# A change to a kernel

A Trainium2 kernel in Tile for eight cores. Each change is traced through the code before it is run; then its result is given, and at the end why.

## The inputs

From the reference program:

~~~python
D_MODEL = 1024
BATCH = 1
SEQ = 256
DEPTH = 2
GRID_W = 64
HEAD_DIM = 64
QUERY_BLOCK = 128
ROPE_THETA = 500000.0
ROPE_FRACTION = 4
LN_EPS = 1e-5
NA_HEADS = 4
NA_ROWS = 8
NA_COLS = 16
DIFF_HEADS = 4
DIFF_QK_DIM = 32
DIFF_V_DIM = 2 * DIFF_QK_DIM
POOL_WINDOWS = (2, 4, 8, 16)
POOL_GROUP = 64
POOL_WIDTH = len(POOL_WINDOWS) * POOL_GROUP
DIL_HEADS = 4
DIL_PATTERNS = ((128, 1), (512, 4), (2048, 16))
N_BRANCHES = 4
BRANCH_WIDTH = 256
COLS_NA = 3 * NA_HEADS * HEAD_DIM
COLS_DIFF = 2 * DIFF_HEADS * 2 * DIFF_QK_DIM + DIFF_HEADS * DIFF_V_DIM
COLS_POOL = POOL_WIDTH
COLS_DIL = len(DIL_PATTERNS) * 3 * DIL_HEADS * HEAD_DIM
COLS_GATE = N_BRANCHES * D_MODEL
IN_SPLITS = (COLS_NA, COLS_NA + COLS_DIFF, COLS_NA + COLS_DIFF + COLS_POOL,
             COLS_NA + COLS_DIFF + COLS_POOL + COLS_DIL)
IN_COLS = IN_SPLITS[-1] + COLS_GATE
N_GROUPS = 4
EXPERTS_PER_GROUP = 8
N_EXPERTS = N_GROUPS * EXPERTS_PER_GROUP
TOP_K = 2
D_EXPERT = 512
MOE_BLOCK = 128
def setup_float32(seed: int = 0) -> dict:
    key = jax.random.key(0)
    ks = jax.random.split(key, 23)
    def nrm(k, shape, scale):
        return jax.random.normal(k, shape, jnp.float32) * scale
    L = DEPTH
    return {
        'x': nrm(ks[0], (BATCH, SEQ, D_MODEL), 1.0),
        'emb_ln_g': 1.0 + nrm(ks[1], (D_MODEL,), 0.02),
        'emb_ln_b': nrm(ks[2], (D_MODEL,), 0.02),
        'w_in': nrm(ks[3], (L, D_MODEL, IN_COLS), D_MODEL ** -0.5),
        'b_gate': nrm(ks[4], (L, COLS_GATE), 0.02),
        'na_rpb': nrm(ks[5], (L, NA_HEADS, 2 * NA_ROWS - 1, 2 * NA_COLS - 1), 0.1),
        'diff_lam': nrm(ks[6], (L, 4, DIFF_QK_DIM), 0.1),
        'diff_subln_g': 1.0 + nrm(ks[7], (L, DIFF_V_DIM), 0.02),
        'pool_w': nrm(ks[8], (L, len(POOL_WINDOWS), POOL_GROUP, POOL_GROUP), POOL_GROUP ** -0.5),
        'pool_scale': 1.0 + nrm(ks[9], (L, POOL_WIDTH), 0.02),
        'w_branch': nrm(ks[10], (L, N_BRANCHES, BRANCH_WIDTH, D_MODEL), BETA * BRANCH_WIDTH ** -0.5),
        'w_out': nrm(ks[11], (L, D_MODEL, D_MODEL), BETA * D_MODEL ** -0.5),
        'ln1_g': 1.0 + nrm(ks[12], (L, D_MODEL), 0.02),
        'ln1_b': nrm(ks[13], (L, D_MODEL), 0.02),
        'router_group_w': nrm(ks[14], (L, D_MODEL, N_GROUPS), D_MODEL ** -0.5),
        'router_group_b': nrm(ks[15], (L, N_GROUPS), 0.01),
        'router_expert_w': nrm(ks[16], (L, D_MODEL, N_EXPERTS), D_MODEL ** -0.5),
        'router_expert_b': nrm(ks[17], (L, N_EXPERTS), 0.01),
        'expert_w_gate': nrm(ks[18], (L, N_EXPERTS, D_MODEL, D_EXPERT), D_MODEL ** -0.5),
        'expert_w_up': nrm(ks[19], (L, N_EXPERTS, D_MODEL, D_EXPERT), BETA * D_MODEL ** -0.5),
        'expert_w_down': nrm(ks[20], (L, N_EXPERTS, D_EXPERT, D_MODEL), BETA * D_EXPERT ** -0.5),
        'ln2_g': 1.0 + nrm(ks[21], (L, D_MODEL), 0.02),
        'ln2_b': nrm(ks[22], (L, D_MODEL), 0.02),
    }
def setup_float32(seed=0):
    import zlib
    import numpy as np
    out = dict(_drawn_inputs(seed))
    spreads = {}
    factors = {'b_gate': 8.0,
     'na_rpb': 25.1,
     'diff_lam': 8.0,
     'diff_subln_g': 29.196,
     'pool_scale': 26.596,
     'router_group_b': 47.977,
     'router_expert_b': 31.385}
    for name, (base, spread) in spreads.items():
        noise = np.random.default_rng([zlib.crc32(name.encode()), seed]).standard_normal(out[name].shape)
        drawn = base * np.exp(spread * noise) if base else spread * noise
        out[name] = jnp.asarray(drawn.astype(out[name].dtype))
    for name, factor in factors.items():
        out[name] = (out[name] * factor).astype(out[name].dtype)
    return out
def setup_inputs():
    return {k: jnp.asarray(v).astype(jnp.bfloat16) for k, v in setup_float32(0).items()}
~~~

## The kernel

This version passes the check below. Parts that the changes do not touch are left out, as marked.

~~~python
import math
import numpy as np
import ml_dtypes
from concourse import mybir
import concourse.bass as bass
BF = mybir.dt.bfloat16
F32 = mybir.dt.float32
ACT = mybir.ActivationFunctionType
OP = mybir.AluOpType
AX = mybir.AxisListType
RG = [list(range(8))]
ALPHA2 = 2.0 * (4.0 ** 0.25)
EPS = 1e-5
NEG = -1e30
L = 2
CAP = 64
ENG = (mybir.EngineType.PE, mybir.EngineType.Activation, mybir.EngineType.DVE)
SLOTS = (2, 0, 1)
QUARTERS = ((0, 0, 512), (0, 512, 512), (1, 0, 512), (1, 512, 256), (1, 768, 256))
def input_shard_spec():
    all8 = ("core_a", "core_b", "hbm")
    head = ("core_b", "hbm")
# ... lines 23 to 39 left out
CF = dict(nbig=(130, 1), t=(131, 1), omt=(132, 1),
          eps=(133, 1), colT=(134, 2), colO=(136, 1), teps=(157, 2), nomt=(159, 1), c123=(160, 3), scale=(144, 3), nscale=(147, 3), mhalf=(150, 1), epsp=(151, 4))
NF = 163
def _lam_init(l):
    return 0.8 - 0.6 * math.exp(-0.3 * l)
def _consts():
# ... lines 46 to 49 left out
    def put(arr, tab, c, name, val):
        o, n = tab[name]
        arr[c, :val.shape[0], o:o + n] = val.reshape(val.shape[0], n)
    eye = np.eye(128, dtype=np.float32)
    tok = np.arange(256)
    def rope_rows(dim, rot, scale_pos):
        half = rot // 2
        inv = np.exp(np.arange(half, dtype=np.float64) * (-2.0 * math.log(500000.0) / rot))
        ang = scale_pos.astype(np.float64)[:, None] * inv[None, :]
        cs, sn = np.cos(ang).T, np.sin(ang).T
        C = np.ones((dim, 256)); S = np.zeros((dim, 256)); partner = np.arange(dim)
        C[:half] = cs; C[half:rot] = cs
        S[:half] = -sn; S[half:rot] = sn
        partner[:half] = np.arange(half) + half
        partner[half:rot] = np.arange(half)
        return C, S, partner
    for c in range(8):
# ... lines 67 to 75 left out
        for slot in range(3):
# ... lines 77 to 80 left out
            else:
                c1, s1, p1 = rope_rows(32, 8, tok)
                C = np.zeros((64, 256)); S = np.zeros((64, 256))
# ... lines 84 to 102 left out
        if t == 0:
# ... lines 104 to 106 left out
            mask[2][(d % 16) != 0] = NEG
        else:
            col = tok % 64
            st = np.clip(col - 8, 0, 48)
# ... lines 111 to 117 left out
        PM = np.zeros((256, 256), np.float32)
# ... lines 119 to 125 left out
        put(b0, CB0, 0, "iota", np.tile(np.arange(64, dtype=np.float32), (128, 1)))
        pp = np.arange(128)
        one = np.ones((128, 1), np.float32)
        sc = np.float32(64 ** -0.5)
        sc = np.array([[sc, sc, sc] if t == 0 else [sc, 32 ** -0.5, 32 ** -0.5]], np.float32)
        put(cf, CF, c, "scale", one * sc)
        put(cf, CF, c, "nscale", -one * sc)
        put(cf, CF, c, "mhalf", one * -0.5)
        put(cf, CF, c, "epsp", one * np.array([[0, EPS, 0, 4 * EPS]], np.float32))
        put(cf, CF, c, "nbig", one * (NEG if t else 0.0))
        put(cf, CF, c, "t", one * t)
        put(cf, CF, c, "omt", one * (1 - t))
        low = (pp >= 64).astype(np.float32)[:, None]
        put(cf, CF, c, "teps", one * np.array([[t / 64.0, EPS if t else 1.0]], np.float32))
        put(cf, CF, c, "eps", np.where((low > 0) & (t == 1), EPS, 1.0).astype(np.float32))
        put(cf, CF, c, "colT", np.concatenate([low * t * (1 - _lam_init(l)) for l in range(L)], 1))
# ... lines 142 to 145 left out
def kernel(tc, ins, outs):
    nc = tc.nc
    out = outs[0]
    V, S, G, T = nc.vector, nc.scalar, nc.gpsimd, nc.tensor
# ... lines 150 to 157 left out
    with tc.sbuf_pool(name="c", bufs=1) as cp, tc.sbuf_pool(name="w", bufs=1) as wp, \
            tc.sbuf_pool(name="a", bufs=1) as ap_, tc.psum_pool(name="ps", bufs=1) as ps:
        nbank = [0]
        def pk(i, dt=F32):
            nbank[0] += 1
            return ps.tile([128, 512 if dt == F32 else 1024], dt, name=f"k{i}_{nbank[0]}", tag=f"k{i}", bufs=1)
        def warm(kb, n, w=512):
            t = pk(kb)
            for _ in range(n):
                T.matmul(t[:, 0:w], cst0[:, 0:128], cst0[:, 0:w], start=True, stop=True)
        cnt = [0]
        def sb(shape, dt, tag, bufs=1):
            cnt[0] += 1
            return ap_.tile(shape, dt, name=f"{tag}_{cnt[0]}", tag=tag, bufs=bufs)
        xt = cp.tile([128, 256], BF, name="xt")
        nc.sync.dma_start(out=xt[:], in_=bass.AP(ins["x"], 0, [[256, 4], [1024, 32], [1, 256]]))
        BLK = cp.tile([128, 128], F32, name="BLK")
        nc.scalar.dma_start(out=BLK[:], in_=d4[:, :])
        lng = cp.tile([128, 3, 2, 2, 256], BF, name="lng")
        for k, nm in enumerate(("emb_ln_g", "emb_ln_b")):
            nc.scalar.dma_start(out=lng[:, 0, 0, k], in_=bass.AP(ins[nm], 0, [[256, 4], [0, 32], [1, 256]]))
        cst0 = cp.tile([128, N0], BF, name="cst0s")
        nc.scalar.dma_start(out=cst0[:], in_=d0[:, :])
        pid = nc.sync.partition_id()
        tt_ = pid // 4
        cst3 = cp.tile([128, NF], F32, name="cst3s")
        nc.sync.dma_start(out=cst3[:], in_=d3[bass.ds(pid, 1)].rearrange("o p f -> (o p) f"))
        def F(name, i=0, n=None):
            o, w = CF[name]
            return cst3[:, o + i:o + i + (n or 1)]
        def B0(name):
            o, w = CB0[name]
            return cst0[:, o:o + w]
        paced, pending, window, queued = [], [], [4], []
        def wdma(out, in_):
            if pending:
                o, i = pending.pop(0)
                nc.sync.dma_start(out=o, in_=i)
            d = nc.sync.dma_start(out=out, in_=in_)
            if len(paced) >= window[0]:
                tc.add_manual_dep(d.ins, paced[-window[0]].ins.name,
                                  mybir.DependencyInfo(mybir.DependencyClass.Sync, mybir.DependencyReason.DATA),
                                  reason="pace")
            paced.append(d)
            return d
        w_in = ins["w_in"]
        def load_att(l, between=None):
            watt = wp.tile([128, 8, 640], BF, name=f"watt{l}", tag="watt", bufs=1)
            src = w_in[l].rearrange("(k p) c -> p k c", p=128)
            cols = []
            for slot in range(3):
                for i, base in enumerate((0, 256, 512)):
                    a = 1792 + 768 * slot + base
                    b = (0, 768, 768)[slot] + base
                    cols.append((a, b))
            pos = {0: 0, 3: 64, 1: 128, 4: 192, 6: 256, 7: 320, 2: 384, 5: 448, 8: 512}
            for i in (6, 7, 0, 3, 1, 4, 2, 5, 8):
                if i == 0 and between:
                    between()
                a, b = cols[i]
                off = nc.s_assert_within(pid * 64 + a + tt_ * (b - a - 256), 0, 8128, skip_runtime_bounds_check_because="index math")
                wdma(out=watt[:, :, pos[i]:pos[i] + 64], in_=src[:, :, bass.ds(off, 64)])
            off = nc.s_assert_within(pid * 64 + 1536 - tt_ * 256, 0, 8128, skip_runtime_bounds_check_because="index math")
            wdma(out=watt[:, :, 576:640], in_=src[:, :, bass.ds(off, 64)])
            return watt
        def within(x, hi):
            return nc.s_assert_within(x, 0, hi, skip_runtime_bounds_check_because="index math")
        n_lo = within(3 - 3 * tt_, 3)
        n_hi = within(2 - tt_, 3)
        goff = [within(7168 + pid * 256 - tt_ * 4096, 7936), within(6144 + pid * 256 - tt_ * 2048, 7936)]
        broff = [within(24 + pid * 2 - tt_ * 32, 30), within(16 + pid * 2 - tt_ * 16, 30)]
        def load_gate(l):
            wg = wp.tile([128, 8, 2, 256], BF, name=f"wgt{l}", tag="wgt", bufs=1)
            src = w_in[l].rearrange("(k p) c -> p k c", p=128)
            for half in range(2):
                for k2 in range(2):
                    wdma(out=wg[:, 4 * k2:4 * k2 + 4, half, :], in_=src[:, 4 * k2:4 * k2 + 4, bass.ds(goff[half], 256)])
            wb = wp.tile([128, 4, 256], BF, name=f"wbr{l}", tag="wbr", bufs=1)
            for half, n in ((0, n_lo), (1, n_hi)):
                wdma(out=wb[half * 64:half * 64 + 64],
                     in_=ins["w_branch"][l, bass.ds(n, 1)].rearrange("o (h p) d -> p (o h) d", p=64))
            wo = wp.tile([128, 2, 1024], BF, name=f"wo{l}", tag="wo", bufs=1)
            for k2 in range(2):
                wdma(out=wo[:, k2], in_=ins["w_out"][l, k2 * 128:k2 * 128 + 128, :])
            return wg, wb, wo
        def load_experts(l):
            for e in range(4):
                exps[l, e] = (wp.tile([128, 8, 512], BF, name=f"eg{l}{e}", tag="eg", bufs=4),
                              wp.tile([128, 8, 512], BF, name=f"eu{l}{e}", tag="eu", bufs=4),
                              wp.tile([128, 4, 1024], BF, name=f"ed{l}{e}", tag="ed", bufs=4))
            order = [(e, q, i) for e in range(4) for q in range(4) for i in (0, 1)]
            order += [(e, q, 2) for p in (0, 2) for q in range(4) for e in (p, p + 1)]
            for e, q, i in order:
                nm = ("expert_w_gate", "expert_w_up", "expert_w_down")[i]
                kk = 4 if i == 2 else 8
                src = ins[nm][l, e].rearrange("(k p) c -> p k c", p=128)
                s = slice(q * kk // 4, (q + 1) * kk // 4)
                queued.append((exps[l, e][i][:, s, :], src[:, s, :]))
        def feed(n, after=None):
            for k in range(n):
                o, i = queued.pop(0)
                d = wdma(o, i)
                if after is not None and k == 0:
                    tc.add_manual_dep(d.ins, after.ins.name,
                                      mybir.DependencyInfo(mybir.DependencyClass.Sync, mybir.DependencyReason.DATA),
                                      reason="pace")
        cst1 = cp.tile([128, N1], BF, name="cst1s")
        watt = [load_att(0, lambda: wdma(cst1[:], d1[bass.ds(pid, 1)].rearrange("o p f -> (o p) f"))), None]
        def B1(name):
            o, w = CB1[name]
            return cst1[:, o:o + w]
        rows = cp.tile([42, 128], BF, name="rows")
        G.memset(rows[:], 0.0)
        cst2 = cp.tile([128, N2], BF, name="cst2s")
        wdma(cst2[:], d2[bass.ds(pid, 1)].rearrange("o p f -> (o p) f"))
        def load_rows(start):
            for l in range(L):
                for half in range(2):
                    r0 = l * 4 + half * 2
                    start(out=rows[r0:r0 + 2, :], in_=ins["b_gate"][l].rearrange("(c p) -> c p", p=128)[bass.ds(broff[half], 2), :])
            start(out=rows[8:10, 64:128], in_=ins["diff_subln_g"][:, :])
            start(out=rows[10:26, :], in_=ins["ln1_g"].rearrange("l (k p) -> (l k) p", p=128))
            start(out=rows[26:42, :], in_=ins["ln1_b"].rearrange("l (k p) -> (l k) p", p=128))
        def B2(name):
            o, w = CB2[name]
            return cst2[:, o:o + w]
        ident = B0("ident")
        pid_t = nc.vector.partition_id()
        t4 = nc.s_assert_within(pid_t // 4 * 4, 0, 4, skip_runtime_bounds_check_because="index math")
        nab = cp.tile([128, 2, L, 256], BF, name="nab")
        dlam = cp.tile([128, L, 4, 32], BF, name="dlam")
        pwr = cp.tile([64, L, 64], BF, name="pwr")
        psr = cp.tile([64, L, 64], BF, name="psr")
        rw = cp.tile([128, L, 8, 36], BF, name="rw")
        rb = cp.tile([32, L, 36], BF, name="rb")
        def attn_params(l, start):
            for r in range(4):
                start(
                    out=nab[64 * (r % 2):64 * (r % 2) + 64, r // 2, l].rearrange("p (a b) -> p a b", a=4),
                    in_=bass.AP(ins["na_rpb"], l * 465 + (7 - r) * 31 - 48, [[1, 64], [31, 4], [1, 64]]))
            if l == 0:
                start(out=dlam[:], in_=bass.AP(ins["diff_lam"], 0, [[0, 128], [1, L * 128]]))
                start(out=pwr[:], in_=ins["pool_w"].rearrange("l o c e -> c (l o) e"))
                start(out=psr[:], in_=bass.AP(ins["pool_scale"], 0, [[0, 64], [1, L * 64]]))
        def mlp_params(l, start):
            start(out=rw[:, l, :, 0:4], in_=ins["router_group_w"][l].rearrange("(k p) c -> p k c", p=128))
            start(out=rw[:, l, :, 4:36], in_=ins["router_expert_w"][l].rearrange("(k p) c -> p k c", p=128))
            start(out=rb[:, l, 0:4], in_=bass.AP(ins["router_group_b"], l * 4, [[0, 32], [1, 4]]))
            start(out=rb[:, l, 4:36], in_=bass.AP(ins["router_expert_b"], l * 32, [[0, 32], [1, 32]]))
            for i, nm in enumerate(("ln1", "ln2")):
                for k, gb_ in enumerate("gb"):
                    start(out=lng[:, 1 + i, l, k], in_=bass.AP(ins[f"{nm}_{gb_}"], l * 1024, [[256, 4], [0, 32], [1, 256]]))
        def later(out, in_):
            pending.append((out, in_))
        exps = {}
        attn_params(0, nc.sync.dma_start)
        load_rows(later)
# ... lines 315 to 325 left out
        def derive():
            lt = cp.tile([128, 4, 32], F32, name="lt")
            dl4 = dlam[:].rearrange("p l (a b) d -> p (l a) b d", b=2)
            G.tensor_mul(lt[:], dl4[:, :, 0, :], dl4[:, :, 1, :])
            ls = cp.tile([128, 4], F32, name="ls")
            V.reduce_sum(ls[:], lt[:], axis=AX.X)
            le = cp.tile([128, 4], F32, name="le")
            S.activation(le[:], ls[:], ACT.Exp)
            coef = cp.tile([128, L, 5], F32, name="coef")
            G.memset(coef[:], 1.0)
            for l in range(L):
                lam = cp.tile([128, 1], F32, name=f"lam{l}")
# ... lines 338 to 341 left out
            pw = cp.tile([64, L, 64], BF, name="pw")
# ... lines 343 to 345 left out
        def derive_rows():
            pb = pk(4, BF)
            T.transpose(pb[:, 0:42], rows[:, :], ident[0:42, 0:42])
            gb = cp.tile([128, 8], F32, name="gb")
            V.tensor_scalar(gb[:], pb[:, 0:8], 0.5, None, OP.mult)
            gl = cp.tile([128, 32], F32, name="gl")
            V.tensor_copy(gl[:], pb[:, 10:42])
            gsub = cp.tile([128, 2], F32, name="gsub")
            V.tensor_mul(gsub[:], pb[:, 8:10], F("colT", 0, 2))
            V.tensor_scalar(gsub[:], gsub[:], F("colO"), None, OP.add)
            return gb, gl, gsub
        def router_tables(l):
            wf = sb([128, 8, 36], F32, "wf")
# ... lines 359 to 364 left out
            V.tensor_copy(bB[:], gl[:, 16 + l * 8:24 + l * 8].unsqueeze(2).broadcast_to([128, 8, 32]))
            pg = pk(6)
            for i in range(2):
                for kc in range(8):
                    T.matmul(pg[0:32, 0:36], B0("ONES")[:, 0:32], wh[:, i, kc, :], start=(i == 0 and kc == 0), stop=(i == 1 and kc == 7))
            for kc in range(8):
                T.matmul(pg[0:32, 64:100], bB[:, kc, :], rw[:, l, kc, :], start=(kc == 0), stop=(kc == 7))
            gs = sb([32, 2, 36], F32, "gs")
            V.tensor_copy(gs[:, 0], pg[0:32, 0:36])
            V.tensor_add(gs[:, 1], pg[0:32, 64:100], rb[:, l, :])
            return wh, gs
        def layer_norm(v, st, eps, i, li, kb, pre=None, mid=None, late=None):
            sq = sb([128, 256], F32, "sq")
            def square():
                S.activation(sq[:], v[:], ACT.Square, accum_out=st[:, 1:2])
            if pre:
                pre(st, square)
            else:
                square()
            pst = pk(kb)
            T.matmul(pst[:, 0:2], BLK[:], st[:, 0:2], start=True, stop=True)
            mv = sb([128, 4], F32, "mv", 2)
            if mid:
                mid()
            else:
                warm(6, 3, 256)
            V.tensor_add(mv[:, 0:2], pst[:, 0:2], F("epsp", 2 * eps, 2))
            V.scalar_tensor_tensor(mv[:, 2:3], mv[:, 0:1], mv[:, 0:1], mv[:, 1:2], OP.mult, OP.subtract, reverse1=True)
            G.tensor_tensor(mv[:, 3:4], mv[:, 2:3], F("mhalf"), OP.pow)
            x1 = sb([128, 256], F32, "x1")
            V.scalar_tensor_tensor(x1[:], v[:], mv[:, 0:1], lng[:, i, li, 0, :], OP.subtract, OP.mult)
            hb = sb([128, 256], BF, "hb", 2)
            last = V.scalar_tensor_tensor(hb[:], x1[:], mv[:, 3:4], lng[:, i, li, 1, :], OP.mult, OP.add)
            if late:
                late(mv)
            if i == 1 and li == 1:
                feed(5, last)
            def full():
                h32 = sb([128, 256], F32, "h32", 2)
                V.scalar_tensor_tensor(h32[:], x1[:], mv[:, 3:4], lng[:, i, li, 1, :], OP.mult, OP.add)
                return h32
            return hb, mv, full
        def exchange(dst, src, **kw):
            with tc.collective(replica_groups=RG, shared_outs=[dst], sems=1) as cc:
                inc = cc.remote_dma_broadcast_einops(dst, src, remote_sem=cc.sems[0], **kw)
                cc.wait_inc(cc.sems[0], inc, acquire=[dst])
        def gates_of(lg, sm, li):
            V.reduce_max(sm[:, 0:1], lg[:, 0:4], axis=AX.X)
            V.tensor_scalar(sm[:, 4:8], lg[:, 0:4], sm[:, 0:1], NEG, OP.is_lt, OP.mult)
# ... lines 414 to 420 left out
            eg4 = sb([32, 4], F32, "eg4")
            S.activation(eg4[:], lg[:, 0:4], ACT.Exp, bias=sm[:, 1:2], accum_out=sm[:, 2:3])
            S.activation(ee[:], em[:], ACT.Exp, bias=sm[:, 16:17])
            V.reciprocal(sm[:, 18:19], sm[:, 2:3])
            eg = sb([32, 32], F32, "egm")
            V.scalar_tensor_tensor(eg[:], em[:], sm[:, 9:10], ee[:], OP.is_ge, OP.mult, accum_out=sm[:, 17:18])
            gg = sb([32, 32], F32, "gg", 2)
            V.reciprocal(sm[:, 19:20], sm[:, 17:18])
            last = V.tensor_scalar(gg[:], eg[:], sm[:, 19:20], sm[:, 18:19], OP.mult, OP.mult)
            if li == 1:
                feed(len(queued), last)
            return gg
        def gather_hT(hb):
            tp = pk(6, BF)
            for cc_ in range(2):
                T.transpose(tp[:, cc_ * 128:cc_ * 128 + 128], hb[:, cc_ * 128:cc_ * 128 + 128], ident)
            hTl = sb([128, 256], BF, "hTl", 2)
            V.tensor_copy(hTl[:], tp[:, 0:256])
            hT = sb([128, 8, 256], BF, "hall")
            exchange(hT[:], hTl[:], repeat="R p f -> S p R f")
            return hT
        def reduce_tokens(part, h32, tag, fill=None):
# ... lines 443 to 445 left out
            if fill:
                fill()
            pv = pk(5)
            sel = B0("selT").rearrange("p (u m) -> p u m", u=2)
            for u in range(2):
# ... lines 451 to 457 left out
        with tc.manual_schedule(engines={mybir.EngineType.PE, mybir.EngineType.Activation, mybir.EngineType.DVE, mybir.EngineType.SP}):
# ... lines 459 to 464 left out
            for l in range(L):
                W = watt[l]
                wg, wb, wo = gates_w[l]
                def mov(kc):
                    j, c2 = kc // 2, kc % 2
                    return hT[:, :, c2 * 128 + j * 32:c2 * 128 + j * 32 + 32]
                mk = B2("mask").rearrange("p (s n) -> p s n", s=3)
                sS = [pk(0), pk(1), pk(2)]
                def masks():
                    for sl in range(3):
                        T.matmul(sS[sl][:], ident, mk[:, sl, :], start=True, stop=False)
                    for q in range(2):
                        T.matmul(sS[0][:, q * 256:q * 256 + 256], B2("identb"), nab[:, q, l, :], start=False, stop=False)
                if l > 0:
                    masks()
                    warm(3, 6)
                else:
                    warm(3, 8)
                hTv = sb([128, 4, 2, 256], BF, "xs")
                for c2 in range(2):
                    V.tensor_copy(
                        hTv[:, :, c2, :].rearrange("p j (r w) -> p j r w", r=8),
                        hT[:, :, c2 * 128:c2 * 128 + 128].rearrange("p r (j w) -> p j r w", j=4))
                p12, p3, pr, pvv = pk(4), pk(5), pk(7), pk(6)
                raw = sb([128, 768], BF, "raw")
                qa = sb([128, 2, 256], BF, "qa")
# ... lines 491 to 497 left out
                def two(x):
                    return x.unsqueeze(1).broadcast_to([128, 2, 256])
                def project(blk, dst):
                    for kc in range(8):
                        T.matmul(dst, W[:, kc, blk * 128:blk * 128 + 128], mov(kc), start=(kc == 0), stop=(kc == 7))
                def values(t2):
                    for kc in range(8):
                        T.matmul(pvv[:, t2 * 256:t2 * 256 + 256], hTv[:, kc // 2, kc % 2, t2 * 128:t2 * 128 + 128],
                                 W[:, kc, 384:640], start=(kc == 0), stop=(kc == 7))
                project(2, p3[:, 0:256])
                S.copy(raw[:, 512:768], p3[:, 0:256])
                project(0, p12[:, 0:256])
                T.matmul(p3[:, 256:512], B1("P3"), raw[:, 512:768], start=True, stop=True)
                V.tensor_mul(qa3[:], raw[:, 512:768], B1("C3"))
                V.tensor_mul(qb3[:], p3[:, 256:512], B1("S3"))
# ... lines 513 to 527 left out
                def score(sl, q):
                    d = sS[sl][:, q * 256:q * 256 + 256]
                    if sl < 2:
                        pr_ = slice(64 * sl, 64 * sl + 64)
                        T.matmul(d, qk12[pr_, 0, q * 128:q * 128 + 128], qk12[pr_, 1, :], start=False, stop=(q == 1))
                    else:
                        T.matmul(d, qk3[0:64, q * 128:q * 128 + 128], k3s[:], start=False, stop=(q == 1))
                for q in range(2):
                    score(2, q)
# ... lines 537 to 542 left out
                E = sb([128, 2, 3, 256], BF, "E")
# ... lines 544 to 551 left out
                dd = sb([128, 2, 3], F32, "dd")
                ds_ = sb([128, 2], F32, "ds")
                dlt = sb([64, 256], BF, "dlt")
                for sl in SLOTS:
                    V.reduce_max(mx[:, :, sl], sS[sl][:].rearrange("p (q n) -> p q n", q=2), axis=AX.X)
                    V.tensor_scalar(nb[:, :, sl], mx[:, :, sl], F("nscale", sl), None, OP.mult)
                    for q in range(2):
                        S.activation(E[:, q, sl, :], sS[sl][:, q * 256:q * 256 + 256], ACT.Exp, bias=nb[:, q, sl:sl + 1],
                                     scale=F("scale", sl), accum_out=den[:, q, sl:sl + 1])
                V.tensor_reduce(nbm[:], nb[:], op=OP.min, axis=AX.X)
                V.tensor_sub(dd[:], nb[:], nbm[:].unsqueeze(2).broadcast_to([128, 2, 3]))
                S.activation(ex[:].rearrange("p q s -> p (q s)"), dd[:].rearrange("p q s -> p (q s)"), ACT.Exp, scale=F("nomt"))
                V.tensor_copy(dlt[:], sh[0:64, 256:512])
                if l == 0:
                    coef, pw = derive()
                pgs = [pk(5), pk(6)]
                def gate(half, ch):
                    for kc in range(8):
                        T.matmul(pgs[half][:, ch * 256:ch * 256 + 256], wg[:, kc, half, ch * 128:ch * 128 + 128], mov(kc), start=(kc == 0), stop=(kc == 7))
                po = pk(3)
                pts = {}
                def flip(sl, kb):
                    tp = pk(kb, BF)
                    for q in range(2):
                        for kc in range(2):
                            T.transpose(tp[:, kc * 256 + q * 128:kc * 256 + q * 128 + 128], E[:, q, sl, kc * 128:kc * 128 + 128], ident)
                    pt = sb([128, 2, 256], BF, "pt", 3)
                    if sl != SLOTS[2]:
                        V.tensor_copy(pt[:].rearrange("p a n -> p (a n)"), tp[:, 0:512])
                    else:
                        S.copy(pt[:, 0, :], tp[:, 0:256])
                        V.tensor_copy(pt[:, 1, :], tp[:, 256:512])
                    pts[sl] = pt
                def attend(sl):
                    for q in range(2):
                        for kc in range(2):
                            T.matmul(po[:, q * 256 + sl * 64:q * 256 + sl * 64 + 64], pts[sl][:, kc, q * 128:q * 128 + 128],
                                     vv[:, kc, sl, :], start=(sl == SLOTS[0] and q == 0 and kc == 0), stop=(sl == SLOTS[2] and kc == 1 and q == 1))
                gate(0, 0)
                gate(0, 1)
                pl_ = pk(4)
                plo = sb([128, 2, 64], F32, "plo")
                for q in range(2):
                    T.matmul(pl_[:, q * 64:q * 64 + 64], dlt[:, q * 128:q * 128 + 128], pw[:, l, :], start=True, stop=True)
                S.copy(plo[:].rearrange("p q d -> p (q d)"), pl_[:, 0:128])
                flip(SLOTS[0], 7)
                gate(1, 0)
# ... lines 599 to 616 left out
                osq = sb([128, 2, 64], F32, "osq")
                ms = sb([128, 2, 2], F32, "ms")
                yt2 = sb([128, 2, 2, 64], BF, "yt2")
                for q in range(2):
                    S.activation(oA[:, q], p4[:, q, 0, :], ACT.Copy, scale=ww[:, q, 0:1])
                for q in range(2):
                    V.scalar_tensor_tensor(oB[:, q], p4[:, q, 2, :], ww[:, q, 4:5], plo[:, q], OP.mult, OP.add)
                for q in range(2):
                    V.scalar_tensor_tensor(oB[:, q], p4[:, q, 1, :], ww[:, q, 3:4], oB[:, q], OP.mult, OP.add)
                for q in range(2):
                    V.scalar_tensor_tensor(osq[:, q], oB[:, q], 1.0, oB[:, q], OP.mult, OP.mult, accum_out=ms[:, q, 0:1])
                V.tensor_scalar(ms[:, :, 1], ms[:, :, 0], F("teps", 0), F("teps", 1), OP.mult, OP.add)
                G.tensor_tensor(ms[:, :, 0], ms[:, :, 1], F("mhalf").broadcast_to([128, 2]), OP.pow)
                for q in range(2):
                    V.scalar_tensor_tensor(oA[:, q], p4[:, q, 1, :], ww[:, q, 1:2], oA[:, q], OP.mult, OP.add)
                for q in range(2):
                    V.scalar_tensor_tensor(yt2[:, q, 0, :], p4[:, q, 2, :], ww[:, q, 2:3], oA[:, q], OP.mult, OP.add)
                if l == 0:
                    gb, gl, gsub = derive_rows()
                V.tensor_mul(yt2[:, :, 1, :], oB[:], ms[:, :, 0:1].broadcast_to([128, 2, 64]))
                warm(7, 10 if l else 6)
                tp = pk(4, BF)
                for q in range(2):
                    T.transpose(tp[:, q * 128:q * 128 + 128], yt2[:, q].rearrange("p h d -> p (h d)"), ident)
                yT = sb([128, 256], BF, "yT", 2)
                V.tensor_scalar(yT[:], tp[:, 0:256], gsub[:, l:l + 1], None, OP.mult)
                warm(7, 10)
                yall = sb([128, 8, 256], BF, "ye")
                exchange(yall[:], yT[:], repeat="R p f -> S p R f")
                th = sb([128, 2, 512], BF, "th")
                for half in range(2):
                    for ch in range(2):
                        S.activation(th[:, half, ch * 256:ch * 256 + 256], pgs[half][:, ch * 256:ch * 256 + 256], ACT.Tanh,
                                     bias=gb[:, l * 4 + half * 2 + ch:l * 4 + half * 2 + ch + 1], scale=0.5)
                V.tensor_scalar(th[:], th[:], 1.0, None, OP.add)
                pj = [pk(0), pk(1)]
                ymine = sb([128, 2, 3, 256], BF, "E")[:].rearrange("p a b n -> p (a b) n")[:, 0:4, :]
                for h in (0, 2):
                    V.tensor_copy(ymine[:, h:h + 2], yall[:, bass.ds(t4 + h, 2), :])
                for ch in range(2):
                    for h in range(4):
                        for half in range(2):
                            hs = slice(half * 64, half * 64 + 64)
                            T.matmul(pj[half][:, ch * 256:ch * 256 + 256], wb[hs, h, ch * 128:ch * 128 + 128], ymine[hs, h, :],
                                     start=(h == 0), stop=(h == 3))
                mg = sb([128, 2, 512], BF, "mg")
                pjb = sb([128, 512], BF, "pjb")
                mrg = sb([128, 2, 256], BF, "mrg")
                for ch in range(2):
                    cs = slice(ch * 256, ch * 256 + 256)
                    S.copy(pjb[:, cs], pj[1][:, cs])
                    V.tensor_mul(mg[:, 0, cs], th[:, 0, cs], pj[0][:, cs])
                    V.tensor_mul(mg[:, 1, cs], th[:, 1, cs], pjb[:, cs])
                    V.tensor_add(mrg[:, ch].rearrange("p (u r w) -> p r u w", u=2, r=8),
                                 mg[:, 0, cs].rearrange("p (r u w) -> p r u w", r=8, u=2),
                                 mg[:, 1, cs].rearrange("p (r u w) -> p r u w", r=8, u=2))
                warm(5, 2)
                mixp = sb([128, 2, 1024], BF, "yp")
                px4 = [pk(i) for i in (2, 3, 7, 4, 6)]
                for ch in range(2):
                    for q, (u, o, w) in enumerate(QUARTERS):
                        T.matmul(px4[q][:, 0:w], mrg[:, ch, u * 128:u * 128 + 128], wo[:, ch, o:o + w], start=(ch == 0), stop=(ch == 1))
                for q, (u, o, w) in enumerate(QUARTERS):
                    last = (V.tensor_copy if q in (1, 4) else S.copy)(mixp[:, u, o:o + w], px4[q][:, 0:w])
                if l == 1:
                    feed(4, last)
                tabs = []
                v, st = reduce_tokens(mixp, h32, "yr", fill=lambda: (warm(1, 5), tabs.append(router_tables(l))))
                wh, gs = tabs[0]
                vh = sb([128, 2, 256], BF, "vh")
                tpv = [pk(0, BF), pk(3, BF)]
                vT = sb([128, 4, 128], BF, "vT")
                pl = pk(1)
                lg = sb([32, 36], F32, "lg")
                sm = sb([32, 32], F32, "sm", 2)
                def turn(i):
                    for c2 in range(2):
                        T.transpose(tpv[i][:, c2 * 128:c2 * 128 + 128], vh[:, i, c2 * 128:c2 * 128 + 128], ident)
                    S.copy(vT[:, 2 * i:2 * i + 2].rearrange("p a n -> p (a n)"), tpv[i][:, 0:256])
                def split(st_, sq_):
                    V.tensor_copy(vh[:, 0], v[:])
                    V.tensor_sub(vh[:, 1], v[:], vh[:, 0])
                    sq_()
                    turn(0)
                def logits():
                    turn(1)
                    for k in range(24):
                        iv, iw, kc = ((0, 0), (0, 1), (1, 0))[k // 8] + (k % 8,)
                        j, c2 = kc // 2, kc % 2
                        T.matmul(pl[0:32, 0:36], vT[:, iv * 2 + c2, j * 32:j * 32 + 32], wh[:, iw, kc, :], start=(k == 0), stop=(k == 23))
                def lg12(mv):
                    V.scalar_tensor_tensor(lg[:], gs[:, 0], mv[0:32, 0:1], pl[0:32, 0:36], OP.mult, OP.subtract)
                    V.scalar_tensor_tensor(lg[:], lg[:], mv[0:32, 3:4], gs[:, 1], OP.mult, OP.add)
# ... lines 710 to 721 left out
                grf = gr_f
                warm(6, 12)
                mk8 = sb([128, 8], BF, "mk8")
                V.tensor_scalar(mk8[:], grf, 0.0, None, OP.is_gt)
                pc = pk(2)
                T.matmul(pc[:, 0:8], B0("U"), mk8[:], start=True, stop=False)
                T.matmul(pc[:, 4:8], B0("ONES"), mk8[:, 0:4], start=False, stop=True)
                T.matmul(pc[:, 8:12], B0("ONES"), mk8[:, 0:4], start=True, stop=False)
                T.matmul(pc[:, 8:12], B0("ONES"), mk8[:, 4:8], start=False, stop=True)
                yp = sb([128, 2, 1024], BF, "yp")
                grb = grf.unsqueeze(2).broadcast_to([128, 8, 64])
                over = []
                pob = sb([128, 8], F32, "pob")
                def routed(p):
# ... lines 736 to 738 left out
                    for u in range(2):
                        V.scalar_tensor_tensor(sel[:, u].rearrange("p (e s) -> p e s", s=64),
                                               (pc if first else pob)[:, u * 4:u * 4 + 4].unsqueeze(2).broadcast_to([128, 4, 64]), 512.0 - 64 * p,
                                               B0("iota").unsqueeze(1).broadcast_to([128, 4, 64]), OP.add, OP.is_equal)
                    (G if first else V).tensor_mul(gsel[:].rearrange("p u (e s) -> p (u e) s", s=64),
                                                   sel[:].rearrange("p u (e s) -> p (u e) s", s=64), grb)
                    xs = sb([128, 8, 256], BF, "xs")
                    for k2 in range(4):
                        px = pk((3, 4, 5, 7)[k2])
                        for i in range(2):
                            for u in range(2):
                                T.matmul(px[:, i * 256:i * 256 + 256], hall[:, k2, u, i * 128:i * 128 + 128], sel[:, u, :],
                                         start=(u == 0), stop=(u == 1))
                        (S.copy if k2 % 2 == 0 else V.tensor_copy)(xs[:, 2 * k2:2 * k2 + 2, :].rearrange("p a n -> p (a n)"), px[:])
                    if first:
                        V.tensor_copy(pob[:], pc[:, 0:8])
                        cnt_ = sb([1, 1], F32, "cnt")
                        cni = sb([1, 1], mybir.dt.int32, "cni", 2)
                        V.reduce_max(cnt_[:], pc[0:1, 8:12], axis=AX.X)
                        V.tensor_copy(cni[:], cnt_[:])
                        over.append(cni)
                    def up(e):
                        eg_, eu_, ed_ = exps[l, e]
                        pgu = pk(e)
                        for kc in range(8):
                            for i, wt in enumerate((eg_, eu_)):
                                for m in range(4):
                                    T.matmul(pgu[:, i * 256 + m * 64:i * 256 + m * 64 + 64], wt[:, kc, m * 128:m * 128 + 128],
                                             xs[:, kc, e * 64:e * 64 + 64], start=(kc == 0 and i == 0 and m == 0),
                                             stop=(kc == 7 and i == 1 and m == 3), skip_group_check=True)
                        tg = sb([128, 256], F32, "tg", 2)
                        S.activation(tg[:], pgu[:, 0:256], ACT.Tanh, scale=0.5)
                        p1 = sb([128, 256], F32, "p1", 2)
                        V.scalar_tensor_tensor(p1[:], tg[:], 1.0, pgu[:, 0:256], OP.add, OP.mult)
                        hh = sb([128, 4, 64], BF, "hh", 4)
                        V.tensor_mul(hh[:].rearrange("p a n -> p (a n)"), p1[:], pgu[:, 256:512])
                        return hh
                    ye = sb([128, 2, 1024], BF, "ye")
                    def down(pr2, hx):
                        for hf in range(2):
                            py = pk(4 + hf + 2 * pr2)
                            for m in range(4):
                                for i in range(2):
                                    T.matmul(py[64 * i:64 * i + 64, :], hx[i][:, m, :], exps[l, 2 * pr2 + i][2][:, m, hf * 512:hf * 512 + 512],
                                             start=(m == 0), stop=(m == 3), tile_position=(0, 64 * i))
                            (S.copy if hf == pr2 else V.tensor_copy)(ye[:, pr2, hf * 512:hf * 512 + 512], py[:])
                    hx = [up(0), up(1), up(2)]
                    tp = pk(6, BF)
                    for pr2 in range(2):
                        for u in range(2):
                            T.transpose(tp[:, (pr2 * 2 + u) * 128:(pr2 * 2 + u) * 128 + 128], gsel[:, u, pr2 * 128:pr2 * 128 + 128], ident)
                    gsT = sb([128, 2, 2, 128], BF, "gsT")
                    S.copy(gsT[:].rearrange("p a b n -> p (a b n)"), tp[:, 0:512])
                    hx.append(up(3))
                    down(0, hx[0:2])
                    down(1, hx[2:4])
                    for q, (u, o, w) in enumerate(QUARTERS):
                        px = pk(q)
                        for pr2 in range(2):
                            T.matmul(px[:, 0:w], gsT[:, pr2, u, :], ye[:, pr2, o:o + w], start=(pr2 == 0), stop=(pr2 == 1))
                        d = yp[:, u, o:o + w]
                        if first:
                            (V.tensor_copy if q in (1, 4) else S.copy)(d, px[:, 0:w])
                        else:
                            V.tensor_add(d, d, px[:, 0:w])
                routed(0)
                most = nc.values_load(over[0][0:1, 0:1], engines=ENG, min_val=0, max_val=256,
                                      skip_runtime_bounds_check_because="a count of 256 tokens")
                with tc.If(most > CAP):
                    for p in range(1, 4):
                        routed(p)
                v, st = reduce_tokens(yp, h32, "yr", fill=lambda: warm(7, 3, 256))
                hb, mv, full = layer_norm(v, st, 1, 2, l, 4)
                if l + 1 < L:
                    hT = gather_hT(hb)
                    h32 = full()
            fin = sb([128, 4, 2, 256], BF, "hall")
            exchange(fin[:].rearrange("p j u c -> p (j u c)"), hb[:], repeat="R (w t) c -> S (R t) (w c)", sizes=dict(w=8))
            for u in range(2):
                nc.sync.dma_start(out=bass.AP(out, u * 16 * 1024, [[32 * 1024, 8], [1024, 16], [256, 4], [1, 256]]), in_=fin[:, :, u, :])
~~~

## The check

Each version is built for the chip and then run in the instruction-level simulator with its race detector on. The run must end, and the outputs must be finite and agree with the reference within bounds. A version can fail by a data race, a semaphore race, a deadlock, NaN or inf, wrong values, a read of memory that it has not written, or a refusal by the build. The simulator fills memory that was never written with NaN and refuses most reads of bytes that still belong to an earlier tile. Tile gives a tile its slot at its first write; tiles of one tag take their slots in the order in which the code first writes them, while other ready work may be reordered; a deadlock over slots is found when the kernel is built. The race detector takes semaphore waits and drains, with what follows from them, as order. Queue order serves between TensorE's matmuls and transposes, except in the row-tile case below; on another engine it does not order a compute instruction's write after an earlier compute instruction's read, whatever the distance. It also counts as data races, when nothing orders them, two engines on one PSUM bank and 32-partition quadrant, reads included; two matmuls from different row tiles of one tiling mode into one bank and quadrant; and two Pool instructions in which different Q7 cores both read or both write the same 16 partitions, the cores being counted from each operand's start partition. A wait on an engine's compute instruction covers its earlier compute instructions. Most reads of SBUF or PSUM bytes last written under another tensor's name are refused, padding included.

## Change 1, to the kernel above

~~~diff
--- before.py
+++ after.py
@@ -229,16 +229,19 @@
         def load_gate(l):
             wg = wp.tile([128, 8, 2, 256], BF, name=f"wgt{l}", tag="wgt", bufs=1)
             src = w_in[l].rearrange("(k p) c -> p k c", p=128)
+            np_ = 1 if l == 0 else 2
             for half in range(2):
-                for k2 in range(2):
-                    wdma(out=wg[:, 4 * k2:4 * k2 + 4, half, :], in_=src[:, 4 * k2:4 * k2 + 4, bass.ds(goff[half], 256)])
+                for k2 in range(np_):
+                    ks = slice(8 // np_ * k2, 8 // np_ * (k2 + 1))
+                    wdma(out=wg[:, ks, half, :], in_=src[:, ks, bass.ds(goff[half], 256)])
             wb = wp.tile([128, 4, 256], BF, name=f"wbr{l}", tag="wbr", bufs=1)
             for half, n in ((0, n_lo), (1, n_hi)):
                 wdma(out=wb[half * 64:half * 64 + 64],
                      in_=ins["w_branch"][l, bass.ds(n, 1)].rearrange("o (h p) d -> p (o h) d", p=64))
             wo = wp.tile([128, 2, 1024], BF, name=f"wo{l}", tag="wo", bufs=1)
-            for k2 in range(2):
-                wdma(out=wo[:, k2], in_=ins["w_out"][l, k2 * 128:k2 * 128 + 128, :])
+            for k2 in range(np_):
+                ks = slice(2 // np_ * k2, 2 // np_ * (k2 + 1))
+                wdma(out=wo[:, ks], in_=ins["w_out"][l].rearrange("(k p) d -> p k d", p=128)[:, ks, :])
             return wg, wb, wo
         def load_experts(l):
             for e in range(4):
@@ -271,10 +274,9 @@
         cst2 = cp.tile([128, N2], BF, name="cst2s")
         wdma(cst2[:], d2[bass.ds(pid, 1)].rearrange("o p f -> (o p) f"))
         def load_rows(start):
-            for l in range(L):
-                for half in range(2):
-                    r0 = l * 4 + half * 2
-                    start(out=rows[r0:r0 + 2, :], in_=ins["b_gate"][l].rearrange("(c p) -> c p", p=128)[bass.ds(broff[half], 2), :])
+            for half in range(2):
+                start(out=rows[half * 4:half * 4 + 4, :].rearrange("(l c) p -> l c p", l=L),
+                      in_=ins["b_gate"].rearrange("l (c p) -> l c p", p=128)[:, bass.ds(broff[half], 2), :])
             start(out=rows[8:10, 64:128], in_=ins["diff_subln_g"][:, :])
             start(out=rows[10:26, :], in_=ins["ln1_g"].rearrange("l (k p) -> (l k) p", p=128))
             start(out=rows[26:42, :], in_=ins["ln1_b"].rearrange("l (k p) -> (l k) p", p=128))
@@ -386,8 +388,10 @@
             mv = sb([128, 4], F32, "mv", 2)
             if mid:
                 mid()
-            else:
+            elif i == 0:
                 warm(6, 3, 256)
+            elif li + 1 < L:
+                warm(6, 4)
             V.tensor_add(mv[:, 0:2], pst[:, 0:2], F("epsp", 2 * eps, 2))
             V.scalar_tensor_tensor(mv[:, 2:3], mv[:, 0:1], mv[:, 0:1], mv[:, 1:2], OP.mult, OP.subtract, reverse1=True)
             G.tensor_tensor(mv[:, 3:4], mv[:, 2:3], F("mhalf"), OP.pow)
@@ -647,7 +651,7 @@
                 for half in range(2):
                     for ch in range(2):
                         S.activation(th[:, half, ch * 256:ch * 256 + 256], pgs[half][:, ch * 256:ch * 256 + 256], ACT.Tanh,
-                                     bias=gb[:, l * 4 + half * 2 + ch:l * 4 + half * 2 + ch + 1], scale=0.5)
+                                     bias=gb[:, half * 4 + l * 2 + ch:half * 4 + l * 2 + ch + 1], scale=0.5)
                 V.tensor_scalar(th[:], th[:], 1.0, None, OP.add)
                 pj = [pk(0), pk(1)]
                 ymine = sb([128, 2, 3, 256], BF, "E")[:].rearrange("p a b n -> p (a b) n")[:, 0:4, :]
@@ -774,14 +778,18 @@
                         V.tensor_mul(hh[:].rearrange("p a n -> p (a n)"), p1[:], pgu[:, 256:512])
                         return hh
                     ye = sb([128, 2, 1024], BF, "ye")
-                    def down(pr2, hx):
-                        for hf in range(2):
-                            py = pk(4 + hf + 2 * pr2)
-                            for m in range(4):
+                    def down(pr2, hx, ms, last):
+                        for m in ms:
+                            for hf in range(2):
                                 for i in range(2):
-                                    T.matmul(py[64 * i:64 * i + 64, :], hx[i][:, m, :], exps[l, 2 * pr2 + i][2][:, m, hf * 512:hf * 512 + 512],
+                                    T.matmul(py[pr2][hf][64 * i:64 * i + 64, :], hx[i][:, m, :], exps[l, 2 * pr2 + i][2][:, m, hf * 512:hf * 512 + 512],
                                              start=(m == 0), stop=(m == 3), tile_position=(0, 64 * i))
-                            (S.copy if hf == pr2 else V.tensor_copy)(ye[:, pr2, hf * 512:hf * 512 + 512], py[:])
+                        if last:
+                            for hf in range(2):
+                                (S.copy if hf == pr2 else V.tensor_copy)(ye[:, pr2, hf * 512:hf * 512 + 512], py[pr2][hf][:])
+                    def combine(pr2):
+                        for q, (u, o, w) in enumerate(QUARTERS):
+                            T.matmul(px5[q][:, 0:w], gsT[:, pr2, u, :], ye[:, pr2, o:o + w], start=(pr2 == 0), stop=(pr2 == 1))
                     hx = [up(0), up(1), up(2)]
                     tp = pk(6, BF)
                     for pr2 in range(2):
@@ -790,17 +798,19 @@
                     gsT = sb([128, 2, 2, 128], BF, "gsT")
                     S.copy(gsT[:].rearrange("p a b n -> p (a b n)"), tp[:, 0:512])
                     hx.append(up(3))
-                    down(0, hx[0:2])
-                    down(1, hx[2:4])
+                    py = [[pk(4), pk(5)], [pk(6), pk(7)]]
+                    down(0, hx[0:2], range(4), True)
+                    down(1, hx[2:4], range(2), False)
+                    px5 = [pk(q) for q in range(5)]
+                    combine(0)
+                    down(1, hx[2:4], range(2, 4), True)
+                    combine(1)
                     for q, (u, o, w) in enumerate(QUARTERS):
-                        px = pk(q)
-                        for pr2 in range(2):
-                            T.matmul(px[:, 0:w], gsT[:, pr2, u, :], ye[:, pr2, o:o + w], start=(pr2 == 0), stop=(pr2 == 1))
                         d = yp[:, u, o:o + w]
                         if first:
-                            (V.tensor_copy if q in (1, 4) else S.copy)(d, px[:, 0:w])
+                            (V.tensor_copy if q in (1, 4) else S.copy)(d, px5[q][:, 0:w])
                         else:
-                            V.tensor_add(d, d, px[:, 0:w])
+                            V.tensor_add(d, d, px5[q][:, 0:w])
                 routed(0)
                 most = nc.values_load(over[0][0:1, 0:1], engines=ENG, min_val=0, max_val=256,
                                       skip_runtime_bounds_check_because="a count of 256 tokens")
~~~

### Trace

1. Hunks, in order.
   - `load_gate`: layer 0 uses one DMA per `wg` half instead of two and one for `wo` instead of two. Layer 1 keeps the split. Tags `wgt` and `wo`.
   - `load_rows`: the four `b_gate` DMAs become two. The row order of `rows[0:8]` goes from (l, half, c) to (half, l, c). The destination is a rearranged SBUF view.
   - `layer_norm`: the `warm(6, 3, 256)` fallback stays for `i == 0`, becomes `warm(6, 4)` for later norms with `li + 1 < L`, and is dropped for the last. Bank 6.
   - `th` activation: the index into `gb` changes.
   - `routed`: `down` takes a range of `m` and iterates `m` outside `hf`. `py` covers banks 4 to 7. `px5` covers banks 0 to 4. `combine` is split around the second half of `down(1)`.

2. `load_gate` at l=0 has `np_ = 1`, so `ks = slice(0, 8)`. `wg[:, 0:8, half, :]` is [128, 8, 256] and `src[:, 0:8, bass.ds(goff[half], 256)]` has the same shape. At l=1 `np_ = 2`, giving slices 0:4 and 4:8, the old pieces. All of `wg` is written in both layers. For `wo` at l=0, `ks = slice(0, 2)`. The source view "(k p) d -> p k d" puts row k*128+p at [p, k], so k=0,1 cover rows 0 to 255, just as `k2 * 128:k2 * 128 + 128` did. At l=1 each `wo[:, k2:k2+1]` is [128, 1, 1024] against an equal source. Partitions come from dim 0 here. Values are unchanged.

3. Does the smaller number of `wdma` calls strand an entry of `pending`? Each `wdma` pops one entry. Layer 0's gate load now makes 2+2+1 = 5 calls instead of 4+2+2 = 8. `load_rows` now queues 2+3 = 5 entries instead of 7. So the queue falls one pop further behind at equal points. The calls around this (lines 315 to 325) are left out. One layer's expert list has 32+16 = 48 DMAs, each of which can pop one entry. The printed lines show no entry left behind, and the placement of the feeds cannot be judged. The pace edge points at `paced[-window[0]]`, always an earlier DMA on the same queue, so a shifted count makes no cycle.

4. `load_rows`, half=0: destination `rows[0:4, :].rearrange("(l c) p -> l c p", l=L)` is [2, 2, 128]. Source `b_gate` viewed "l (c p) -> l c p" has 32 chunks per layer. `bass.ds(broff[half], 2)` starts at most at 30, so it stays in range, and gives [2, 2, 128]. Element (l, c) goes to row half*4 + l*2 + c. For half=1 the rows are 4 to 7. All eight rows are covered, and rows 8 onward are untouched.

5. Is that destination legal? Its dims are step two rows count 2, step one row count 2, step 1 count 128. The Trainium skill's page on DMA warns that an SBUF-side pattern whose non-leading dim steps whole partitions builds and runs, yet mis-addresses, because the DGE takes the partition from dim 0 only. Taken literally, (l, c=1) would go one row past partition 0 or 2, leaving rows 1 and 3 at the zeros of `G.memset(rows[:], 0.0)`; finite wrong gate biases would follow. Against that, here the outer step is exactly count times the inner step (2 rows = 2 × 1 row). The pattern is therefore four consecutive partitions in order, identical to `rows[0:4, :]`, unlike the skill's `p k f` example, where the order is permuted. A destination of plain rows with a source split into more dims is already used: `xt[:]` is [128, 256] against a source of [4, 32, 256]. Whether the view is collapsed before descriptors are made is not printed. This remains the open risk of the change.

6. Does the reader follow the new order? `derive_rows` transposes `rows`, so `gb[:, r]` is row r. The activation uses `half * 4 + l * 2 + ch`, which equals step 4's position. For l=1, half=0, ch=1 the index is 3, row 3 = (half 0, l 1, c 1). For l=1, half=1, ch=1 it is 7. The largest index is within `gb`'s eight columns. `pb[:, 8:10]` and `pb[:, 10:42]` are unmoved.

7. `layer_norm` warm-ups. `warm(6, 4)` writes 512 columns of a fresh bank 6 tile from `cst0`, the same width as `warm(3, 8)`. At the end of layer 0 the prior bank 6 user is `py[1][0]`, evacuated by `down(1, ..., True)` before. The statistics sit in bank 4, so no reader shares bank 6. `gather_hT` takes bank 6 afterwards on TensorE. For the last norm the warm-up disappears. Its output was never read, and `mv` still waits on `pst` in its own bank.

8. `down` loops. First trip, pr2=0, m=0: hf=0 writes bank 4, partitions 0-63 (i=0) then 64-127 (i=1), then hf=1 writes bank 5. Each has `start=(m == 0)`. Does one start clear the other's bits? The zero region is bank × quadrants written, and i=0 and i=1 use quadrants 0-1 and 2-3. The two hf groups are in different banks. Middle trip m=1 adds, and m=3 stops. Tile positions (0, 0) and (0, 64) differ in column, not row, so no row-tile collision exists.

9. Copies after `last`: `py[0][0]` goes by ScalarE and `py[0][1]` by VectorE into both halves of `ye[:, 0]`. For pr2=1, hf=0 is VectorE and hf=1 ScalarE. All 1024 columns of each are written before the corresponding `combine` reads them. In `down(1, hx[2:4], range(2), False)` nothing is copied, and banks 6 and 7 stay open with m=0,1. `range(2, 4)` resumes with start False. Between them only `combine(0)` runs, in banks 0 to 4, so their bits survive.

10. Slots. Bank 6 held `tp`, read by the `gsT` copy before `py[1][0]`'s first write. Banks 4, 5 and 7 held `px`, copied into `xs`. `px5[0..3]` follow the four `pgu` tiles; each is last read by its `hh` multiply, and `hx[3]` is already needed by `down(1)`. `px5[4]` is bank 4 after `py[0][0]`. Its release needs the ScalarE copy issued in `down(0, ..., True)`, which needs only `down(0)`'s matmuls. PE therefore never waits on something behind its own later work, and no slot cycle appears.

11. `combine(0)` starts one group in each of five banks: (0,0,512), (0,512,512), (1,0,512), (1,512,256), (1,768,256). `combine(1)` adds `gsT[:, 1, u, :]` times `ye[:, 1]` with start False into the same columns. No other start hits banks 0 to 4 between. The copies to `yp` follow, with the same widths, covering both 1024-column halves. In the overflow branch `V.tensor_add` takes one PSUM input and one SBUF input, which is legal. Closures `py` and `px5` are assigned before their first calls.

12. The expert reordering, warm-ups, weight loads and `gb` index all trace to the same sums. The riskiest new access is the two-dim partition view in `load_rows`. It spans four contiguous rows, 0:4 or 4:8, as the slice `rows[half * 4:half * 4 + 4, :]` fixes, so it should act as plain rows. If it does not, the first visible fault would be wrong gate values. The forecast is that the version passes, with that reservation.

Verdict before the run: it passes the check (chance of passing: 66 in 100).

### Result

The version read memory that it had not written, or went out of bounds.

~~~text
concourse.bass_interp.WorkerFailure: Worker process crashed during simulation: 1 (exit code 1), 2 (exit code 1), 3 (exit code 1), 4 (exit code 1), 5 (exit code 1), 6 (exit code 1), 7 (exit code 1), 8 (exit code 1)
Worker 1 raised ValueError: rows_132: access pattern [[256, 2], [1, 256]] at element offset 0, with 2-byte elements, spans bytes [0, 512) of each partition, counted from the tensor's first byte there, but the tensor's bytes there are [0, 256). On trn2 a run past the end does not wrap into the next partition: it lands on whatever is allocated after the tensor in the same one. Keep the access inside the tensor, or allocate one tensor that covers the whole range
(The other workers' errors are in this exception's `raised`, and on stderr.)
~~~

## Trying a fix

Step 5 found this fault, then argued it away. `rows_132` is `rows`; `[[256, 2], [1, 256]]` is the `(l c)` view with c and p merged, 512 bytes against a 256-byte row. The destination needs plain `rows[half * 4:half * 4 + 4, :]`; only the DRAM source may keep the split.

~~~diff
--- before.py
+++ after.py
@@ -276,5 +276,5 @@
         def load_rows(start):
             for half in range(2):
-                start(out=rows[half * 4:half * 4 + 4, :].rearrange("(l c) p -> l c p", l=L),
+                start(out=rows[half * 4:half * 4 + 4, :],
                       in_=ins["b_gate"].rearrange("l (c p) -> l c p", p=128)[:, bass.ds(broff[half], 2), :])
             start(out=rows[8:10, 64:128], in_=ins["diff_subln_g"][:, :])
~~~

Dim 0 of the destination now names four consecutive partitions, and each run is 128 elements, inside the row. The source still yields (l, c, p) in the order that `gb` is indexed by. The new risk is the shape difference, [4, 128] against [2, 2, 128], but `xt` is already loaded from [4, 32, 256]. The crash may have hidden a fault in the reordered `down` and `combine`, or in the pending queue; both trace cleanly as far as printed. Chance of passing: 82 in 100.

The patched version passed the check.

The patched version passed, which confirms that plain rows on the SBUF side, with the split left in DRAM, end the overrun; it was not run on a chip. The patch cures the fault, adds no order and gives up nothing: `b_gate` still loads in two DMAs. The reordered `down` and `combine`, the gate loads and the warm-ups passed only together, so no hunk is proven alone.

## Why change 1 failed

The rule that decides the case, from the Trainium skill's DMA page: an SBUF operand takes its partitions from dim 0 only, and a later step of a whole row stays in the same partition. That `l` and `c` together describe four consecutive rows changes nothing. Before the change each `b_gate` DMA wrote `rows[r0:r0 + 2, :]`, with both rows in dim 0. By the same page a chip would also be harmed: the second half of each run lands in whatever follows `rows` in that partition, and rows 1, 3, 5 and 7 would keep the memset's zeros (not run).

The trace in hindsight. Step 5 reached the deciding place, gave the rule and even derived rows 1 and 3 staying zero. It then set the point aside with "identical to `rows[0:4, :]`", leaning on a collapse of the view that it admitted is not printed, and kept it only as an open risk. The rule it cited makes no exception for steps that nest.

Its comparison with `xt` was false support: there `out=xt[:]` is plain and only the source side is split, which is what the patched version does. Multiplying out the last two dims, 2 × 128 elements in a 128-element row, would have shown the overrun before the run. The trace also missed that the second half of each run leaves the tensor, so the failure is an out-of-bounds access rather than the wrong values it named.

Step 4's "Element (l, c) goes to row half*4 + l*2 + c" and "All eight rows are covered" hold only for the flat reading, on which step 6's claim that the reader follows the new order also rests, and step 12 repeats it. The counts in steps 2 and 3 and the index arithmetic in step 6 hold.

To carry over. When a change merges DMAs through a rearranged SBUF view, write out the view's steps: if a dim after the first steps by a whole row, or the dims after the first together run past the row's end, the access runs on inside the partition that dim 0 gave, even when the rows are consecutive. Only a destination walked through a DGE shape register is exempt. Split the DRAM side instead.
